# A change to a kernel

A Trainium2 kernel in raw Bass. Each change is traced through the code before it is run; then its result is given, and at the end why.

## The inputs

From the reference program:

~~~python
D_MODEL = 1024
BATCH = 1
SEQ = 256
DEPTH = 1
DEC_BATCH = 1
DEC_SEQ = 2048
PAST_LEN = 128
N_ATTN_HEADS = 4
QK_DIM = 64
V_DIM = 2 * QK_DIM
ATTN_WIDTH = N_ATTN_HEADS * V_DIM
QK_WIDTH = N_ATTN_HEADS * 2 * QK_DIM
N_FOURIER_GROUPS = 4
FOURIER_GROUP_DIM = 128
FOURIER_WIDTH = N_FOURIER_GROUPS * FOURIER_GROUP_DIM
MIX_WIDTH = ATTN_WIDTH + FOURIER_WIDTH
IN_WIDTH = 2 * QK_WIDTH + ATTN_WIDTH + FOURIER_WIDTH
D_FF = -(-8 * D_MODEL // (3 * 256)) * 256
ROPE_THETA = 10000.0
Q_BLOCK = 128
LN_EPS = 1e-5
ALPHA = (2 * DEPTH) ** 0.25
BETA = (8 * DEPTH) ** -0.25
N_MOD = 6
kernel_name = 'hymba_fnet_diffattn_deepnorm_encoder'
_drawn_inputs = setup_inputs
def setup_inputs(seed: int = 0) -> dict:
    key = jax.random.key(seed)
    ks = jax.random.split(key, 24)
    nrm = lambda k, shape, s: jax.random.normal(k, shape, jnp.float32) * s
    w_in = nrm(ks[4], (DEPTH, D_MODEL, IN_WIDTH), D_MODEL ** -0.5)
    v_scale = jnp.concatenate([jnp.ones((2 * QK_WIDTH,), jnp.float32),
                               jnp.full((ATTN_WIDTH,), BETA, jnp.float32),
                               jnp.ones((FOURIER_WIDTH,), jnp.float32)])
    w_in = w_in * v_scale
    return {
        'x_prompt': nrm(ks[0], (BATCH, SEQ, D_MODEL), 1.0),
        'x_sample': nrm(ks[1], (DEC_BATCH, DEC_SEQ, D_MODEL), 1.0),
        'c_prompt': nrm(ks[2], (BATCH, D_MODEL), 1.0),
        'c_sample': nrm(ks[3], (DEC_BATCH, D_MODEL), 1.0),
        'w_ada': nrm(ks[5], (DEPTH, D_MODEL, N_MOD * D_MODEL), 0.1 * D_MODEL ** -0.5),
        'b_ada': nrm(ks[6], (DEPTH, N_MOD * D_MODEL), 0.01),
        'w_in': w_in,
        'lambda_q1': nrm(ks[7], (DEPTH, QK_DIM), 0.1),
        'lambda_k1': nrm(ks[8], (DEPTH, QK_DIM), 0.1),
        'lambda_q2': nrm(ks[9], (DEPTH, QK_DIM), 0.1),
        'lambda_k2': nrm(ks[10], (DEPTH, QK_DIM), 0.1),
        'subln_g': 1.0 + nrm(ks[11], (DEPTH, V_DIM), 0.02),
        'w_fourier': nrm(ks[12], (DEPTH, N_FOURIER_GROUPS, FOURIER_GROUP_DIM, FOURIER_GROUP_DIM), FOURIER_GROUP_DIM ** -0.5),
        'w_out': nrm(ks[13], (DEPTH, MIX_WIDTH, D_MODEL), BETA * MIX_WIDTH ** -0.5),
        'ln1_g': 1.0 + nrm(ks[14], (DEPTH, D_MODEL), 0.02),
        'ln1_b': nrm(ks[15], (DEPTH, D_MODEL), 0.02),
        'w_gate': nrm(ks[16], (DEPTH, D_MODEL, D_FF), BETA * D_MODEL ** -0.5),
        'w_up': nrm(ks[17], (DEPTH, D_MODEL, D_FF), BETA * D_MODEL ** -0.5),
        'w_down': nrm(ks[18], (DEPTH, D_FF, D_MODEL), BETA * D_FF ** -0.5),
        'ln2_g': 1.0 + nrm(ks[19], (DEPTH, D_MODEL), 0.02),
        'ln2_b': nrm(ks[20], (DEPTH, D_MODEL), 0.02),
    }
def setup_inputs(seed=0):
    import zlib
    import numpy as np
    out = dict(_drawn_inputs(seed))
    spreads = {}
    factors = {'lambda_q1': 31.712,
     'lambda_k1': 49.64,
     'lambda_q2': 24.467,
     'lambda_k2': 38.392,
     'subln_g': 61.69,
     'ln1_g': 23.651,
     'ln1_b': 23.459,
     'ln2_g': 23.545,
     'ln2_b': 24.214,
     'w_gate': 4.852,
     'w_up': 4.733,
     'w_down': 4.731}
    for name, (base, spread) in spreads.items():
        noise = np.random.default_rng([zlib.crc32(name.encode()), seed]).standard_normal(out[name].shape)
        drawn = base * np.exp(spread * noise) if base else spread * noise
        out[name] = __import__('jax').numpy.asarray(drawn.astype(out[name].dtype))
    for name, factor in factors.items():
        out[name] = (out[name] * factor).astype(out[name].dtype)
    return out
~~~

## The kernel

This version passes the check below. Parts that the changes do not touch are left out, as marked.

~~~python
from contextlib import ExitStack
import math
import concourse.bass as bass
from concourse import mybir
F32 = mybir.dt.float32
F32R = mybir.dt.float32r
ALU = mybir.AluOpType
ACT = mybir.ActivationFunctionType
AX_X = mybir.AxisListType.X
P = 128
D = 1024
KD = D // P
PROMPT, SAMPLE = 256, 2048
PT, ST = PROMPT // P, SAMPLE // P
NT = PT + ST
HEADS, QK, MAPS = 4, 64, 2
GROUPS = 4
WIDTH = 2048
MOD = 6 * D
# ... lines 20 to 26 left out
SH1, SC1, G1, SH2, SC2, G2 = range(6)
# ... lines 28 to 36 left out
    def sem(self, name):
        self.sems.append(self.nc.alloc_semaphore(f"{self.tag}_{name}"))
        return self.sems[-1]
# ... lines 40 to 68 left out
def project(nc, keep, x, cT, w_ada, b_ada, lam_in, mod_rows, w_in, w_hi, rope, qs_d, ks_d, v_d, up_d, fold_d, b0_d, mid_d, q_landed, k_first, stored):
    with ExitStack() as ctx:
# ... lines 71 to 103 left out
        cols = qk_tp[:, 0, 0, 0:4 * KD].rearrange("p (n r) -> p n r", r=2)
# ... lines 105 to 130 left out
        ORDER = list(range(PT, NT)) + list(range(PT))
# ... lines 132 to 141 left out
        def _(sp):
# ... lines 143 to 167 left out
            def store_qk(t):
                sp.wait_ge(qklo_done, t + 1)
                cols = slice(ORDER[t] * P, (ORDER[t] + 1) * P)
# ... lines 171 to 187 left out
            def piece(n):
# ... lines 189 to 195 left out
                place, landed, _ = raw_piece(n)
                sp.dma_start(place, w_in[k * P:(k + 1) * P, at]).then_inc(landed, 16)
            sp.dma_start(c_in[:], cT).then_inc(c_landed, 16)
            pieces = 0
            for i in range(KD):
# ... lines 201 to 221 left out
                for n in range(pieces, pieces + (0, 0, 1, 2, 2, 2, 2, 1)[i]):
                    piece(n)
                    pieces = n + 1
# ... lines 225 to 253 left out
        def _(act):
# ... lines 255 to 264 left out
            def split_w(n):
                k, at = w_in_piece(n)
                place, landed, use = raw_piece(n)
# ... lines 268 to 352 left out
        def _(pe):
# ... lines 354 to 362 left out
            def products(c, k, slot):
                cols = slice(c * 512, (c + 1) * 512)
# ... lines 365 to 436 left out
        def _(dve):
            half = QK // 2
# ... lines 439 to 461 left out
            def rotate(t, c):
# ... lines 463 to 466 left out
                src = acc[:, c, :].rearrange("p (m d) -> p m d", d=QK)
# ... lines 468 to 613 left out
def ring_order():
    place = {}
# ... lines 616 to 629 left out
def load_queries(sp, w_hi, qs_d, m, landed):
    head, pair = divmod(m, ST // 2)
    cols = slice(PROMPT + pair * 2 * P, PROMPT + (pair + 1) * 2 * P)
# ... lines 633 to 638 left out
def attention(nc, keep, w_hi, q_landed, k_first, left, qs_d, ks_d, v_d, att_d, ahead, up_d, tab_p, w_f, chan):
    with ExitStack() as ctx:
# ... lines 641 to 643 left out
        place = ring_order()
# ... lines 645 to 673 left out
        ring = s.ps("ring", [P, 4, P])
# ... lines 675 to 702 left out
        def _(sp):
# ... lines 704 to 735 left out
            for N in range(LAST_STEP + 1):
# ... lines 737 to 740 left out
                if N == 2 * ST:
                    sp.dma_start(ahead[:, 0, :], up_d[0]).then_inc(ahead_landed, 16)
                    sp.dma_start(ahead[:, 1, :], tab_p[0]).then_inc(ahead_landed, 16)
                    sp.dma_start(ahead[:, 2, :].rearrange("p (g d) -> p g d", g=GROUPS), w_f.rearrange("g p d -> p g d")).then_inc(ahead_landed, 16)
                    sp.dma_start(ahead[:, 3, 0:2 * P].rearrange("p (t c) -> p t c", t=2), chan.rearrange("t p c -> p t c")).then_inc(ahead_landed, 16)
# ... lines 746 to 753 left out
                for m in quads_with(lambda m: turned_in(m) + 3, N):
                    sp.wait_ge(*split_of(m))
                    for part, tile in ((0, f_hi), (1, f_lo)):
                        src = tile[:, m % 2, :].bitcast(F32)
                        if is_prompt(last_of(m)):
                            i = 2 * (last_of(m) - SAMPLE_STEPS)
                            sp.dma_start(att_d[part, i:i + 2].rearrange("h c t -> c h t")[:, :, 0:PROMPT],
                                         src.rearrange("p (h t) -> p h t", h=2)).then_inc(stored[m % 2], 16)
                        else:
                            head, quarter = divmod(m, ST // 4)
                            cols = slice(PROMPT + quarter * 512, PROMPT + (quarter + 1) * 512)
                            sp.dma_start(att_d[part, head][:, cols], src).then_inc(stored[m % 2], 16)
# ... lines 766 to 769 left out
        def _(pe):
# ... lines 771 to 799 left out
            def turn(key, tiles):
                if place[key]:
                    pe.wait_ge(ring_read, place[key])
# ... lines 803 to 811 left out
            def sum_values(m, chunk):
                if chunk == 0:
                    N = last_of(m)
                    pe.wait_ge(ring_read, place[N, w_items(N) - 1] + 1)
# ... lines 816 to 851 left out
        def _(act):
            def take(key):
                act.wait_ge(ring_full, place[key] + 1)
            def store_weights(C, item):
# ... lines 856 to 859 left out
                if is_prompt(C):
                    dst = w_p[:, m % 2, 2 * item:2 * item + 2, :].rearrange("p k (t q) -> p t k q", t=PT)
                    src = ring[:].rearrange("p (t k) q -> p t k q", t=PT)
                else:
                    dst = w[:, m % 2, 4 * item:4 * item + 4, C % 4 * P:(C % 4 + 1) * P]
                    src = ring[:]
                nc.scalar.activation(dst, src, ACT.Copy).then_inc(ring_read, 1)
            def exponential(N, mp, h):
# ... lines 868 to 873 left out
                if is_prompt(N):
                    act.wait_ge(bound_done, quad_of(N) - 1)
                    for i in range(4):
                        cols = slice(i * PROMPT, (i + 1) * PROMPT)
# ... lines 878 to 883 left out
            for N in range(LAST_STEP):
                C = N - 2
                for g in range(4):
                    for m in quads_with(turned_in, N) if g == 0 else ():
                        act.wait_ge(sum_done, m + 1)
                        if m >= 2:
                            act.wait_ge(ring_full, place["y", m - 2] + 1)
                        nc.scalar.activation(o_sum[:, m % 2, :], o[:], ACT.Copy).then_inc(osum_done, 1)
                    for m in quads_with(turned_in, N) if g == 1 else ():
# ... lines 893 to 895 left out
                        nc.scalar.activation(y[:, m % 2, :, :], ring[:], ACT.Copy, scale=keep["lam_scale"][:, 0:1]).then_inc(ring_read, 1)
                    for m in quads_with(lambda m: turned_in(m) + 2, N) if g == 3 else ():
# ... lines 898 to 900 left out
                        nc.scalar.activation(f_raw[:, m % 2, :], ring[:], ACT.Copy, scale=keep["subln_g"][:, 0:1]).then_inc(ring_read, 1)
# ... lines 902 to 907 left out
        def _(pool):
# ... lines 909 to 920 left out
            def squares(m):
                pool.wait_ge(ring_read, place["y", m] + 1)
# ... lines 923 to 925 left out
            def rescale(m):
# ... lines 927 to 932 left out
                if m >= 2:
                    pool.wait_ge(ring_full, place["z", m - 2] + 1)
                nc.gpsimd.tensor_tensor(z[:, slot], y[:, slot], rstd[:, slot].unsqueeze(2).to_broadcast([P, 4, P]),
                                        ALU.mult).then_inc(zs_done, 1)
            def split_out(m):
                pool.wait_ge(ring_read, place["z", m] + 1)
# ... lines 939 to 956 left out
        def _(dve):
# ... lines 958 to 994 left out
            def weigh(B, half):
# ... lines 996 to 1002 left out
                m.then_inc((w_done, w2_done)[half], 1)
            def variance(m):
                slot = m % 2
                if is_late(m):
                    dve.wait_ge(ring_read, place["y", m] + 1)
# ... lines 1008 to 1020 left out
            def split_out(m):
                dve.wait_ge(ring_read, place["z", m] + 1)
# ... lines 1023 to 1052 left out
OPERANDS = 7
# ... lines 1054 to 1062 left out
def fourier_to_end(nc, keep, ahead, x, fold_d, b0_d, mid_d, up_d, tab_p, tab_s, signs, att_d, w_out, mod_rows, ln1_g, ln1_b, x1_d, h7_d,
                   a_d, dn7_d, out_d, w_gu, w_dn, ln2_g, ln2_b, y):
    with ExitStack() as ctx:
# ... lines 1066 to 1068 left out
        plain = s.sb("plain", [P, 17408])
# ... lines 1070 to 1072 left out
        def cut_plain(at, dims, names, **sizes):
            n = math.prod(sizes.values()) * dims
            return plain[:, at:at + n].rearrange(f"p ({names} z) -> p {names} z", **sizes)
# ... lines 1076 to 1131 left out
        BLOCKS, TILES, PARTS = NT // BLOCK_TILES, BLOCK_TILES, FT // 2
        PAIRS = TILES // 2
# ... lines 1134 to 1136 left out
        PHASES = 2 * PARTS * BLOCKS
# ... lines 1138 to 1141 left out
        spare = cut_plain(7168, 512, "i", i=2)
        early = cut(7168, 512, "i", i=8)
        raw, alt = cut_plain(2048, 512, "i h", i=2, h=2), cut_plain(10240, D, "i", i=2)
        io = cut_plain(4096, D, "i", i=2)
        both, less = plain[:, 6144:6656], plain[:, 6656:7168]
        up = cut_plain(7168, HALF, "i c", i=2, c=2)
        sils = [cut_plain(at, HALF, "i c", i=2, c=2) for at in (8704, 12288)]
        dnt, t_new = cut_plain(13824, 512, "i d", i=2, d=2), cut_plain(15872, 512, "n", n=3)
        io2 = ahead[:].rearrange("p (i h) c -> p i (h c)", i=2)
        FIRST_DOWN = OPERANDS * PHASES
        PASS_PAIRS = (4, 3, 4)
        FIRST_PAIR = (0, 4, 7)
        QUEUE = NT // 2
        UNITS = 3 * QUEUE
        STAGE = 7
        W_AT = ((14336, 15360, 16384), (23552, 24576, 25600), (18432, 19456, 26624), (28672, 7168, 8192),
                (29696, 30720, 31744), (33792, 34816, 11264), (12288, 13312, 21504))
        A_AT = (10240, 17408, 27648, 9216, 32768, 20480, 22528)
# ... lines 1160 to 1172 stand in the diff
        raw_landed, io_landed, alt_landed = s.sem("raw_landed"), s.sem("io_landed"), s.sem("alt_landed")
        wsum_done = s.sem("wsum_done")
        whi_done, wlo_done = s.sem("whi_done"), s.sem("wlo_done")
        h_landed = [s.sem(f"h_landed{i}") for i in range(14)]
        hhi_done, hlo_pool, hlo_dve = s.sem("hhi_done"), s.sem("hlo_pool"), s.sem("hlo_dve")
        prod_done, x_done, silu_done = s.sem("prod_done"), s.sem("x_done"), s.sem("silu_done")
        part_taken = s.sem("part_taken")
# ... lines 1180 to 1186 stand in the diff
        a2hi_done, a2lo_done = s.sem("a2hi_done"), s.sem("a2lo_done")
        down_done, first_done, taken = s.sem("down_done"), s.sem("first_done"), s.sem("taken")
        back_landed = [s.sem("back_landed0"), s.sem("back_landed1")]
        out_stored = [s.sem(f"out_stored{i}") for i in range(3)]
        row2_landed, gate2_landed = s.sem("row2_landed"), s.sem("gate2_landed")
        joined, var_done, rstd_done, normed = s.sem("final_done"), s.sem("var_done"), s.sem("rstd_done"), s.sem("normed")
# ... lines 1193 to 1203 left out
        def raw_ready(F):
            sem = {"io": io_landed, "alt": alt_landed, "raw": raw_landed}[place_of(F)]
            return sem, 32 * sum(place_of(f) == place_of(F) for f in range(F + 1))
# ... lines 1207 to 1215 left out
        END = PARTS * BLOCKS - 1
# ... lines 1217 to 1234 left out
        def pass_of(u):
            return u // QUEUE
        def pairs_in(u):
            return PASS_PAIRS[u // QUEUE]
        def piece_at(c, p, t):
            return PIECES.index((c, p, t))
        def piece_free(m):
            c, p, t = PIECES[m]
            if c == 0:
# ... lines 1244 to 1249 stand in the diff
        def piece_low(m):
            vector = piece_on_vector(m)
            return (w2lo_dve if vector else w2lo_pool), sum(piece_on_vector(i) == vector for i in range(m + 1))
        def pieces_of(c, p, ts):
            return [piece_at(c, p, t) for t in ts]
        def w2(p, t):
            at = 1024 * p if t == 3 else W_AT[p][t]
            return rounded[:, at:at + 512], rounded[:, at + 512:at + 1024]
        def a2(p, u):
            hi, lo = (rounded[:, at:at + 512].rearrange("p (t z) -> p t z", z=P) for at in (A_AT[p], A_AT[p] + 512))
            return hi[:, 0:pairs_in(u)], lo[:, 0:pairs_in(u)]
        def a2_raw(p, u):
            return a_in[(OPERANDS * u + p) % SLOTS].rearrange("p (t z) -> p t z", z=P)[:, 0:pairs_in(u)]
# ... lines 1263 to 1265 left out
        def a2_free(p, u):
            return (down_done, OPERANDS * (u - 1) + p + 1) if u else (prod_done, OPERANDS * (PHASES - 1) + A_FREE[p])
        def ring_place(n):
            return 2 + n % 6 if n < 24 else (n - 22) % 8
        def place_read(n):
            before = [m for m in range(max(0, n - 8), n) if ring_place(m) == ring_place(n)]
            if not before:
                return {2: (tp_done, NT - 4), 3: (tp_done, NT - 4), 4: (gated1, NT - 1), 5: (gated1, NT - 1)}.get(
# ... lines 1274 to 1283 left out
        def out_place(u):
            return (u - 2 * QUEUE) % 3 if u >= 2 * QUEUE else u % 2
        def stored_by(u):
            n = u - 2 * QUEUE
            done = 16 * (u // 2 + 1) if n < 0 else 16 * QUEUE * (n % 3 < 2) + 32 * (n // 3 + 1)
# ... lines 1289 to 1296 stand in the diff
            return 2 * (u - 2 * QUEUE) + 1 - c
        def out_row(u, c):
            return outs[out_place(u)][:, c].rearrange("p d z -> p (d z)")
        def low_half(b, j, q):
            vector = q in on_vector(b, j)
            n = sum((p in on_vector(e, i)) == vector for e in range(b + 1) for i in range(OPERANDS) for p in range(PAIRS)
# ... lines 1303 to 1313 left out
        def h_ready(b, c):
            i = c % RINGS[b]
            before = sum(len(range(i, CHUNKS7, RINGS[e])) for e in range(b) if i < RINGS[e])
# ... lines 1317 to 1323 left out
        def _(sp):
# ... lines 1325 to 1346 left out
            def load_gate(g):
                tile = gate if g else gate_p
                sp.dma_start(tile, mod_rows[g:g + 1, G1 * D:(G1 + 1) * D].to_broadcast([P, D])).then_inc(row1_landed, 16)
            def store_operand(t, j, src, done):
                pos = (t - PT) % NT
                dst = h7_d[pos // BLOCK_TILES, j, pos % BLOCK_TILES // 2].rearrange("p (k q) -> p k q", q=P)
                sp.dma_start(dst, src).then_inc(done, 16)
# ... lines 1354 to 1371 left out
            def weights(F):
# ... lines 1373 to 1376 left out
                elif before:
                    sp.wait_ge(wlo_done, OPERANDS * (before[-1] + 1))
# ... lines 1379 to 1385 left out
            def hidden(b, j, q):
# ... lines 1387 to 1389 left out
                elif c == 0 and b == 0:
                    sp.wait_ge(mlo_done, PT + 12)
                    sp.wait_ge(wlo_done, OPERANDS)
                elif c == 4 and b == 0:
                    sp.wait_ge(mlo_done, NT)
                elif c == 6 and b == 0:
                    sp.wait_ge(mixed, GROUPS * 5)
                elif c == 0 and b == 1:
                    sp.wait_ge(wlo_done, OPERANDS * 3)
                elif c == 4 and b == 1:
                    sp.wait_ge(x1_done, NT)
                elif c == 0:
# ... lines 1402 to 1404 left out
            def store_a(G):
                b, part = divmod(G, PARTS)
                def store(p, src):
                    return sp.dma_start(a_d[PAIRS * b:PAIRS * (b + 1), p, :, part, :].rearrange("q p z -> p q z"),
                                        src.rearrange("p (q z) -> p q z", z=P))
                sil, sums = sils[G % 2], [up[:, i, c, :] for i, c in SUM_PLACE]
                for n, p, src in ((1, 0, sil[:, 0, 0, :]), (2, 3, sil[:, 1, 0, :]), (3, 4, sil[:, 1, 1, :])):
                    sp.wait_ge(mult_done, 4 * G + n)
                    store(p, src).then_inc(a_stored[G % 2], 16)
# ... lines 1414 to 1431 left out
            def store_down(t):
                sp.wait_ge(t_done, t + 1)
                for n, src in enumerate((t_new[:, 0, :], t_new[:, 1, :], t_new[:, 2, :], dnt[:, 0, 1, :])):
# ... lines 1435 to 1447 stand in the diff
                if r == 0:
                    sp.wait_ge(tsum_stored, 64 * NT // 2)
                    for i in range(2):
                        sp.wait_ge(a_stored[i], 64 * (END // 2 - i))
                    sp.wait_ge(s_stored, 48 * (END - 1))
                elif r == 4:
                    for done in low_halves(BLOCKS - 1):
                        sp.wait_ge(*done)
                elif r >= SLOTS:
                    sp.wait_ge(a2lo_done, r - SLOTS + 1)
                if u == QUEUE and p == 0:
                    for i in range(2):
                        sp.wait_ge(a_stored[i], 64 * (END // 2 + 1 - i))
                    sp.wait_ge(s_stored, 48 * (END + 1))
                k, n = FIRST_PAIR[c], pairs_in(u)
                sp.dma_start(a_in[r % SLOTS][:, 0:n * P], a_d[q, p, :, k:k + n, :].rearrange("p t z -> p (t z)")).then_inc(
                    a2_landed[r % SLOTS], 16)
            def store_out(u):
                c, q = divmod(u, QUEUE)
                sp.wait_ge(joined, 2 * (u + 1))
                sp.dma_start(out_d[c, q], outs[out_place(u)][:].rearrange("p c d z -> p (c d z)")).then_inc(stored_by(u)[0], 16)
            def load_back(u):
                c, q = divmod(u, QUEUE)
                if u < 2:
                    sp.wait_ge(wlo_done, OPERANDS * PHASES)
                    for i in range(2):
                        sp.wait_ge(a_stored[i], 64 * (END // 2 + 1 - i))
                        sp.wait_ge(x1_stored[i], 16 * NT // 2)
                    sp.wait_ge(s_stored, 48 * (END + 1))
                elif u < 2 * QUEUE + 2:
                    sp.wait_ge(joined, 2 * (u - 1))
                else:
                    sp.wait_ge(var_done, 2 * (u - 2 * QUEUE - 1))
                if c:
                    sp.wait_ge(*stored_by(u - QUEUE))
                    sp.dma_start(back[u % 2][:].rearrange("p c z -> p (c z)"), out_d[c - 1, q]).then_inc(back_landed[u % 2], 16)
# ... lines 1484 to 1494 stand in the diff
                sp.dma_start(norm_g, ln2_g.to_broadcast([P, D])).then_inc(row2_landed, 16)
                sp.dma_start(norm_b, ln2_b.to_broadcast([P, D])).then_inc(row2_landed, 16)
            def finish(u):
                for c in (1, 0):
                    n = tile_number(u, c)
                    sp.wait_ge(*((y_pool, n - NT + 5) if NT - 5 < n < NT - 2 else (y_done, n + 1 if n < NT - 4 else n - 1)))
                    sp.dma_start(y[FFN_ORDER[2 * (u - 2 * QUEUE) + c]], out_row(u, c)).then_inc(stored_by(u)[0], 16)
# ... lines 1502 to 1505 left out
            for i in range(2, CHUNKS):
# ... lines 1507 to 1509 left out
                if i == 8:
# ... lines 1511 to 1513 left out
                    sp.dma_start(norm1_b, ln1_b.to_broadcast([P, D])).then_inc(row1_landed, 16)
# ... lines 1515 to 1522 left out
            sp.dma_start(norm1_g, ln1_g.to_broadcast([P, D])).then_inc(row1_landed, 16)
# ... lines 1524 to 1559 left out
            def step(b, part, G):
# ... lines 1561 to 1566 left out
                if closes(b, part):
                    for c in range(RINGS[b + 1], 2 * PAIRS + RINGS[b + 1]):
                        hidden(b + 1, c // PAIRS, c % PAIRS)
# ... lines 1570 to 1580 stand in the diff
                    store_sums(NT - 2)
                if t is not None:
                    store_down(t)
                if closes(b, part):
                    for c in range(2 * PAIRS + RINGS[b + 1], CHUNKS7):
                        hidden(b + 1, c // PAIRS, c % PAIRS)
                store_a(G)
                if G < END:
                    weights(2 * G + 4)
# ... lines 1590 to 1613 stand in the diff
                sp.wait_ge(*stored_by(UNITS - 1 - i))
        @block.scalar
        def _(act):
            def split_chunk(i):
# ... lines 1618 to 1621 left out
                nc.scalar.activation(tab_hi[:, i % 2, :], tab_raw[i % 3], ACT.Copy).then_inc(tabhi_done, 1)
# ... lines 1623 to 1626 left out
                nc.scalar.activation(op_hi[:, i % 3, :], op_raw[i % 3], ACT.Copy).then_inc(ophi_done, 1)
            def split_wo(k):
                act.wait_ge(wo_landed[k % 2], 16 * (k // 2 + 1))
                nc.scalar.activation(wo_hi[:, k, :], wo_raw[:, k % 2, :], ACT.Copy).then_inc(wo_hi_done, 1)
            def split_sums(part):
# ... lines 1632 to 1634 left out
                for g in range(GROUPS):
                    nc.scalar.activation(sum_hi[:, g, :], bank[:, first_bank(part) + g, :], ACT.Copy).then_inc(shi_done, 1)
            def take_direct(part):
                for g in range(GROUPS):
# ... lines 1639 to 1641 left out
                    nc.scalar.activation(direct[:, g, :], bank[:, first_bank(part) + g, :], ACT.Copy).then_inc(direct_done, 1)
            def split_m(t):
# ... lines 1644 to 1648 left out
                nc.scalar.activation(m_hi[:, t % 2, HEADS:, :], f_of(t), ACT.Copy).then_inc(mhi_done, 1)
# ... lines 1650 to 1678 left out
            def split_w(F, j):
# ... lines 1680 to 1689 left out
                nc.scalar.activation(w_hi[:, j, :], operand(F, j), ACT.Copy).then_inc(whi_done, 1)
            def split_h(b, j):
                if b and j > 1:
                    act.wait_ge(prod_done, OPERANDS * (2 * PARTS * b - 1) + j - 1)
                elif b > 1:
                    act.wait_ge(prod_done, OPERANDS * 2 * PARTS * (b - 1))
                elif b:
# ... lines 1697 to 1699 left out
                elif j > 4:
                    act.wait_ge(acc_done, NT)
                elif j:
                    act.wait_ge(wo_used, (3, 4, 6, 7)[j - 1])
                for q in range(PAIRS):
                    act.wait_ge(*h_ready(b, PAIRS * j + q))
                    src = h_in(b, PAIRS * j + q).rearrange("p (k t) -> p k t", t=P)
                    nc.scalar.activation(h_hi(b, j)[:, :, q * P:(q + 1) * P], src, ACT.Copy).then_inc(hhi_done, 1)
            def copy_first(F, dst):
                act.wait_ge(prod_done, OPERANDS * F + 1)
                nc.scalar.activation(dst, part_bank(F, 0), ACT.Copy).then_inc(x_done, 1)
            def first_of_gate(G):
                if G > 1:
                    act.wait_ge(a_stored[G % 2], 64 * (G // 2))
                elif G:
# ... lines 1715 to 1719 left out
            def silu(G, i, c):
                act.wait_ge(part_taken, (OPERANDS - 1) * 2 * G + 3 + A_ORDER.index((i, c)))
                tile = sils[G % 2][:, i, c, :]
# ... lines 1723 to 1731 stand in the diff
                nc.scalar.activation(a2(p, u)[0], a2_raw(p, u), ACT.Copy).then_inc(a2hi_done, 1)
            def first_of_unit(u):
# ... lines 1734 to 1739 stand in the diff
                    for done in pieces_read():
                        act.wait_ge(*done)
                else:
                    act.wait_ge(*stored_by(u - 3))
                nc.scalar.activation(outs[out_place(u)][:, 0, 0, :], out_bank(OPERANDS * u), ACT.Copy).then_inc(first_done, 1)
            def moments(u, c):
                n = tile_number(u, c)
                tile, at, unused = out_row(u, c), mv[:, n % 4, :], back[u % 2][:, c, :]
                act.wait_ge(joined, 2 * (2 * QUEUE) + n + 1)
                nc.scalar.activation(unused, tile, ACT.Copy, accum_out=at[:, 0:1])
                act.drain()
                nc.scalar.activation(at[:, 4:5], at[:, 0:1], ACT.Copy, scale=-1.0 / D)
                act.drain()
                nc.scalar.activation(unused, tile, ACT.Square, bias=at[:, 4:5], accum_out=at[:, 1:2]).then_inc(var_done, 1)
            def normalise(u, c):
# ... lines 1755 to 1757 left out
                if u == UNITS - 1:
                    nc.scalar.activation(at[:, 5:6], at[:, 4:5], ACT.Copy, scale=at[:, 3:4])
                    act.drain()
                nc.scalar.activation(tile, tile, ACT.Identity, bias=at[:, 5:6], scale=at[:, 3:4]).then_inc(normed, 1)
            for i in range(CHUNKS):
                split_chunk(i)
                if i == 0:
                    act.wait_ge(chan_done, 1)
                    for tr in range(2):
                        nc.scalar.activation(chan_hi[:, tr, :], bank[:, 4 + tr, :], ACT.Copy).then_inc(chi_done, 1)
                if i == 1:
                    act.wait_ge(small_landed, 16 * 3)
                    nc.scalar.activation(across, across_raw, ACT.Copy).then_inc(signs_done, 1)
                    nc.scalar.activation(b0_hi, b0_raw, ACT.Copy).then_inc(b0hi_done, 1)
                    act.wait_ge(mid_summed, 1)
                    nc.scalar.activation(mid_hi[:], bank[:, 6, 0:2 * GROUPS].rearrange("p (g c) -> p g c", c=2), ACT.Copy).then_inc(midhi_done, 1)
# ... lines 1774 to 1776 left out
                if i == last_chunk(PROMPT_SET) + 4:
                    for g in range(GROUPS):
                        act.wait_ge(mixed, g + 1)
                        nc.scalar.activation(f_p[:, g, :], bank[:, g, 0:PROMPT], ACT.Copy).then_inc(fp_done, 1)
# ... lines 1781 to 1807 left out
            def step(b, part, G):
# ... lines 1809 to 1828 left out
                for j in range(OPERANDS):
# ... lines 1830 to 1833 left out
                    if G < END:
# ... lines 1835 to 1845 left out
            for u in range(UNITS):
                c = pass_of(u)
                for j in range(OPERANDS):
                    if j == 0:
                        first_of_unit(u)
                    if u + 1 < UNITS:
                        split_a2(u + 1, j)
# ... lines 1853 to 1859 stand in the diff
                            moments(u - 1, 1 - j)
                        if j in (3, 4):
                            normalise(u - 1, 4 - j)
            for c in (1, 0):
                normalise(UNITS - 1, c)
        @block.gpsimd
        def _(pool):
# ... lines 1867 to 1901 left out
            def split_w(F, j):
                pool.wait_ge(whi_done, OPERANDS * F + j + 1)
                nc.gpsimd.tensor_tensor(w_lo[:, j, :], operand(F, j), w_hi[:, j, :].bitcast(F32), ALU.subtract).then_inc(wlo_done, 1)
            def split_h(b, j):
                for q in range(PAIRS):
# ... lines 1907 to 1910 left out
                    src = h_in(b, PAIRS * j + q).rearrange("p (k t) -> p k t", t=P)
                    cols = slice(q * P, (q + 1) * P)
                    nc.gpsimd.tensor_tensor(h_lo(b, j)[:, :, cols], src, h_hi(b, j)[:, :, cols].bitcast(F32), ALU.subtract).then_inc(hlo_pool, 1)
            def split_piece(m):
# ... lines 1915 to 1921 stand in the diff
                nc.gpsimd.tensor_tensor(lo, a2_raw(p, u), hi.bitcast(F32), ALU.subtract).then_inc(a2lo_done, 1)
            def rstd(u, c):
# ... lines 1924 to 1950 left out
            for t in range(NT - 1):
                if 2 <= t + 1 < NT:
                    split_m(t + 1)
                for j in {14: (0, 1, 2, 3), 15: (4, 5, 6)}.get(t, ()):
# ... lines 1955 to 1967 left out
            def step(b, part, G):
# ... lines 1969 to 1973 left out
                for j in range(OPERANDS):
                    if G < END:
# ... lines 1976 to 1989 left out
            for u in range(UNITS):
                c = pass_of(u)
                for j in range(OPERANDS):
                    if u + 1 < UNITS:
# ... lines 1994 to 2000 stand in the diff
            for c in (1, 0):
                scale_and_shift2(UNITS - 2, c)
            for c in (1, 0):
                last_rstd(UNITS - 1, c)
        @block.tensor
        def _(pe):
# ... lines 2007 to 2036 left out
            def channels(dst, tr, g, hi, lo, start, stop):
                rows = slice(g * P, (g + 1) * P)
                nc.tensor.matmul(dst, chan_hi[:, tr, rows], hi, start=start, stop=False)
                nc.tensor.matmul(dst, chan_hi[:, tr, rows], lo, start=False, stop=False)
                return nc.tensor.matmul(dst, chan_lo[:, tr, rows], hi, start=False, stop=stop)
            def mix_channels(part):
                for g in range(GROUPS):
                    pe.wait_ge(slo_done, GROUPS * (part + 1) + g + 1)
                    if part == PROMPT_SET:
                        for tr in range(2):
                            cols = slice(tr * PROMPT, (tr + 1) * PROMPT)
# ... lines 2048 to 2063 left out
            def products(t, half):
# ... lines 2065 to 2073 left out
                for k in range(4 * half, 4 * half + 4):
                    if t == 0:
                        pe.wait_ge(wo_lo_done, k + 1)
                    for c in range(2):
                        cols = slice(c * 512, (c + 1) * 512)
# ... lines 2079 to 2118 left out
            def phase(b, part, F):
                for j in range(OPERANDS):
# ... lines 2121 to 2126 left out
                    pe.wait_ge(wlo_done, OPERANDS * F + j + 1)
# ... lines 2128 to 2135 left out
                    for k in range(4):
                        cols = slice(k * P, (k + 1) * P)
# ... lines 2138 to 2141 left out
            def unit(u):
                c, n = pass_of(u), pairs_in(u)
                for p in range(OPERANDS):
                    at = OPERANDS * u + p
                    if u % QUEUE == 0:
                        for t in range(n):
                            pe.wait_ge(*piece_low(piece_at(c, p, t)))
# ... lines 2149 to 2151 left out
                    hi, lo = a2(p, u)
# ... lines 2153 to 2165 left out
        def _(dve):
# ... lines 2167 to 2248 left out
            def sums_w(F):
                dve.wait_ge(*raw_ready(F))
                if F:
                    dve.wait_ge(wlo_done, OPERANDS * F)
# ... lines 2253 to 2257 left out
            def last_sum_w(F):
                less = sums_of(F)[1]
                dve.wait_ge(wlo_done, OPERANDS * F + 2)
                nc.vector.tensor_tensor(less, raw_block(F, 0, 1), less, ALU.subtract).then_inc(wsum_done, 1)
            def split_h(b, j):
                for q in on_vector(b, j):
                    r = chunk_of(b, j, q)
                    dve.wait_ge(hhi_done, r + 1)
                    src = h_in(b, PAIRS * j + q).rearrange("p (k t) -> p k t", t=P)
                    cols = slice(q * P, (q + 1) * P)
                    nc.vector.tensor_tensor(h_lo(b, j)[:, :, cols], src, h_hi(b, j)[:, :, cols].bitcast(F32), ALU.subtract).then_inc(hlo_dve, 1)
# ... lines 2269 to 2304 left out
                tile = sils[G % 2][:, i, c, :]
                nc.vector.tensor_tensor(tile, tile, up[:, i, c, :], ALU.mult).then_inc(mult_done, 1)
            def split_piece(m):
# ... lines 2308 to 2314 stand in the diff
                dve.drain()
                nc.vector.tensor_tensor(s3, a11, a21, ALU.subtract).then_inc(asum_done, 1)
                dve.drain()
# ... lines 2318 to 2322 left out
            def take_product(u, p):
                tile = outs[out_place(u)]
                c11, c12, c21, c22 = (tile[:, c, d, :] for c in range(2) for d in range(2))
                src = out_bank(OPERANDS * u + p)
# ... lines 2327 to 2329 left out
                if p == 5:
                    nc.vector.tensor_tensor(c22, c22, src, ALU.add)
                dst, first = ((c12, c11), (c22, c12), (c11, c11), (c21, c22), (c12, c12), (c12, c12))[p - 1]
                nc.vector.tensor_tensor(dst, first, src, ALU.add).then_inc(taken, 1)
                dve.drain()
# ... lines 2335 to 2343 stand in the diff
                else:
                    nc.vector.scalar_tensor_tensor(tile, back[u % 2][:, c, :], ALPHA, tile, ALU.mult, ALU.add).then_inc(joined, 1)
# ... lines 2346 to 2350 left out
                dve.drain()
                nc.vector.tensor_tensor(tile, tile, norm_b, ALU.add).then_inc(y_done, 1)
# ... lines 2353 to 2362 stand in the diff
                nc.vector.bn_stats(stats2[:, c, d, :], half)
            def variance(u, c):
# ... lines 2365 to 2514 left out
def layer(nc, a):
    def scratch(name, shape, dt=F32):
        return nc.dram_tensor(name, shape, dt, kind="Internal").ap()
    mod_rows = scratch("scr_mod_rows", [2, MOD])
# ... lines 2519 to 2539 left out
        keep["ahead"] = ahead = s.sb("ahead", [P, 4, 512])
# ... lines 2541 to 2614 left out
~~~

## The check

Each version is built for the chip and then run in the instruction-level simulator with its race detector on. The run must end, and the outputs must be finite and agree with the reference within bounds. A version can fail by a data race, a semaphore race, a deadlock, NaN or inf, wrong values, a read of memory that it has not written, or a refusal by the build. The simulator fills memory that was never written with NaN and refuses most reads of bytes that still belong to an earlier tile.

## Change 1, to the kernel above

~~~diff
--- before.py
+++ after.py
@@ -1160,13 +1160,14 @@
         W_FREE = ((0, 0, 0, 2), (0, 0, 0, 4), (2, 2, 1, 6), (2, 3, 3, 7), (4, 4, 4, 3), (5, 5, 6, 5), (7, 7, 7, 7))
         A_FREE = (0, 1, 2, 3, 5, 6, 7)
         PIECES = [(c, p, t) for c, ts in ((0, (0, 1, 2, 3)), (1, (0, 1, 2)), (2, (3,)), (2, (0, 1, 2))) for p in range(OPERANDS) for t in ts]
-        stage = cut_plain(13824, 512, "i", i=STAGE)
-        a_in = [plain[:, at + i * 512:at + (i + 1) * 512] for at in (0, 4096) for i in range(4)] + [ahead[:, i, :] for i in range(4)]
+        FIRST_PLACES, FIRST_PIECES = 11, 4 * OPERANDS
+        stage = [plain[:, at:at + 512] for at in (*range(13824, 17408, 512), *range(10240, 12288, 512))]
+        a_in = [plain[:, at + i * 512:at + (i + 1) * 512] for at in (0, 4096) for i in range(4)] + [ahead[:, i, :] for i in range(2)]
         SLOTS = len(a_in)
         SUM_PLACE = ((1, 1), (0, 1), (1, 0))
         outs = [cut_plain(at, 512, "c d", c=2, d=2) for at in (2048, 10240, 15360)]
         back = [cut_plain(at, D, "c", c=2) for at in (6144, 8192)]
-        gate2 = plain[:, 12288:12288 + D]
+        gate2, gate2_p = plain[:, 12288:12288 + D], ahead[:, 2:4, :].rearrange("p h c -> p (h c)")
         norm_g, norm_b = (plain[:, 13312 + i * D:13312 + (i + 1) * D] for i in range(2))
         mv = s.sb("mv", [P, 4, 7])
         stats2 = mv1
@@ -1180,7 +1181,7 @@
         mult_done = s.sem("mult_done")
         a_stored = [s.sem("a_stored0"), s.sem("a_stored1")]
         dnt_landed, t_done, t_stored = s.sem("dnt_landed"), s.sem("t_done"), s.sem("t_stored")
-        stage_landed = [s.sem(f"stage_landed{i}") for i in range(STAGE)]
+        stage_landed = [s.sem(f"stage_landed{i}") for i in range(FIRST_PLACES)]
         w2hi_done, w2lo_pool, w2lo_dve = s.sem("w2hi_done"), s.sem("w2lo_pool"), s.sem("w2lo_dve")
         asum_done, s_stored = s.sem("asum_done"), s.sem("s_stored")
         a2_landed = [s.sem(f"a2_landed{i}") for i in range(SLOTS)]
@@ -1244,6 +1245,12 @@
                 return prod_done, OPERANDS * (PHASES - 1) + W_FREE[p][t]
             last = QUEUE - 1 if c == 1 or t == 3 else 2 * QUEUE - 1
             return down_done, OPERANDS * last + p + 1
+        def piece_place(m):
+            return m % FIRST_PLACES if m < FIRST_PIECES else (m - FIRST_PIECES) % STAGE
+        def piece_use(m):
+            return sum(piece_place(i) == piece_place(m) for i in range(m + 1))
+        def piece_freed_by(m):
+            return [i for i in range(m) if piece_place(i) == piece_place(m)][-1:]
         def piece_on_vector(m):
             c, p, t = PIECES[m]
             return t < 2 or (c == 0 and t == 2 and p % 2 == 1)
@@ -1289,8 +1296,8 @@
             return out_stored[out_place(u)], done
         def back_ready(u):
             return back_landed[u % 2], 16 * sum(2 if v < QUEUE else 1 for v in range(u % 2, u + 1, 2))
-        def gate2_ready(u):
-            return gate2_landed, 16 * (2 * pass_of(u) + 1 + (u % QUEUE == QUEUE - 1))
+        def gate2_of(u):
+            return gate2_p if u % QUEUE == QUEUE - 1 else gate2
         def pieces_read():
             return [piece_low(len(PIECES) - 1), piece_low(len(PIECES) - 2)]
         def tile_number(u, c):
@@ -1435,13 +1442,15 @@
                     sp.dma_start(dn7_d[t, n], src).then_inc(t_stored, 16)
             def load_piece(m):
                 c, p, t = PIECES[m]
-                if m >= STAGE:
-                    sp.wait_ge(*piece_low(m - STAGE))
-                elif m == 0:
+                for i in piece_freed_by(m):
+                    sp.wait_ge(*piece_low(i))
+                if m == 0:
                     sp.wait_ge(t_stored, 64 * PARTS)
+                if m == STAGE:
+                    sp.wait_ge(wlo_done, OPERANDS * (PHASES - 1))
                 k = FIRST_PAIR[c] + t
                 src = w_dn[k][:, {0: 0, 3: D, 6: D + 512}[p]:][:, 0:512] if p in (0, 3, 6) else dn7_d[k, (1, 2, 4, 5).index(p)]
-                sp.dma_start(stage[:, m % STAGE, :], src).then_inc(stage_landed[m % STAGE], 16)
+                sp.dma_start(stage[piece_place(m)], src).then_inc(stage_landed[piece_place(m)], 16)
             def load_a(r):
                 u, p = divmod(r, OPERANDS)
                 c, q = divmod(u, QUEUE)
@@ -1484,11 +1493,9 @@
                 else:
                     for i in range(2):
                         sp.dma_start(back[u % 2][:, i, :], x1_d[FFN_ORDER[2 * q + i]]).then_inc(back_landed[u % 2], 16)
-            def load_gate2(u):
-                if u:
-                    sp.wait_ge(joined, 2 * u)
-                row = int(u % QUEUE != QUEUE - 1)
-                sp.dma_start(gate2, mod_rows[row:row + 1, G2 * D:(G2 + 1) * D].to_broadcast([P, D])).then_inc(gate2_landed, 16)
+            def load_gate2():
+                for row, place in ((1, gate2), (0, gate2_p)):
+                    sp.dma_start(place, mod_rows[row:row + 1, G2 * D:(G2 + 1) * D].to_broadcast([P, D])).then_inc(gate2_landed, 16)
             def rows_of_the_norm():
                 for done in pieces_read():
                     sp.wait_ge(*done)
@@ -1570,11 +1577,11 @@
                 if G < END:
                     weights(2 * G + 3)
                 else:
-                    for m in range(STAGE):
+                    for m in range(FIRST_PLACES):
                         load_piece(m)
                     for r in range(SLOTS):
                         load_a(r)
-                    for m in range(STAGE, 4 * OPERANDS):
+                    for m in range(FIRST_PLACES, 4 * OPERANDS):
                         load_piece(m)
                 if G == 1:
                     store_h2(NT - 1)
@@ -1590,24 +1597,29 @@
             parts(step, 1)
             pieces = 4 * OPERANDS
             load_back(0)
-            load_gate2(0)
+            load_gate2()
             for u in range(UNITS):
                 for r in range(SLOTS + OPERANDS * u, min(SLOTS + OPERANDS * (u + 1), OPERANDS * UNITS)):
                     load_a(r)
+                changes = u in (QUEUE - 1, 2 * QUEUE - 1)
+                if changes:
+                    for n in range(4):
+                        load_piece(pieces)
+                        pieces += 1
                 if 0 < u <= 2 * QUEUE:
                     store_out(u - 1)
-                if u and u % QUEUE in (0, QUEUE - 1):
-                    load_gate2(u)
-                if u + 1 < UNITS:
+                if u + 1 < UNITS and not changes:
                     load_back(u + 1)
                 if u == 2 * QUEUE:
                     rows_of_the_norm()
                 if u > 2 * QUEUE + 1:
                     finish(u - 2)
-                for n in range({QUEUE - 2: STAGE, QUEUE - 1: 3 * OPERANDS - STAGE, QUEUE: OPERANDS,
-                                2 * QUEUE - 2: STAGE, 2 * QUEUE - 1: 3 * OPERANDS - STAGE}.get(u, 0)):
+                for n in range({QUEUE - 2: STAGE, QUEUE - 1: 3 * OPERANDS - STAGE - 4, QUEUE: OPERANDS,
+                                2 * QUEUE - 2: STAGE, 2 * QUEUE - 1: 3 * OPERANDS - STAGE - 4}.get(u, 0)):
                     load_piece(pieces)
                     pieces += 1
+                if changes:
+                    load_back(u + 1)
             finish(UNITS - 2)
             finish(UNITS - 1)
             for i in range(3):
@@ -1723,9 +1735,9 @@
                 nc.scalar.activation(tile, tile, ACT.Silu).then_inc(silu_done, 1)
             def split_piece(m):
                 c, p, t = PIECES[m]
-                act.wait_ge(stage_landed[m % STAGE], 16 * (m // STAGE + 1))
+                act.wait_ge(stage_landed[piece_place(m)], 16 * piece_use(m))
                 act.wait_ge(*piece_free(m))
-                nc.scalar.activation(w2(p, t)[0], stage[:, m % STAGE, :], ACT.Copy).then_inc(w2hi_done, 1)
+                nc.scalar.activation(w2(p, t)[0], stage[piece_place(m)], ACT.Copy).then_inc(w2hi_done, 1)
             def split_a2(u, p):
                 act.wait_ge(*a2_ready(p, u))
                 act.wait_ge(*a2_free(p, u))
@@ -1734,6 +1746,8 @@
                 act.wait_ge(down_done, OPERANDS * u + 1)
                 if u < 2:
                     act.wait_ge(wlo_done, OPERANDS * PHASES)
+                    for m in (FIRST_PIECES - 1, FIRST_PIECES - 2):
+                        act.wait_ge(*piece_low(m))
                 elif u < 2 * QUEUE + 2:
                     act.wait_ge(*stored_by(u - 2))
                 elif u == 2 * QUEUE + 2:
@@ -1853,7 +1867,7 @@
                     if c < 2 and u % QUEUE == QUEUE - 1:
                         for m in pieces_of(c + 1, j, (0, 1, 2)):
                             split_piece(m)
-                    if u == QUEUE + 1 + j:
+                    if u == QUEUE + 1 + j // 2:
                         split_piece(piece_at(2, j, 3))
                     if u > 2 * QUEUE:
                         if j in (0, 1):
@@ -1915,7 +1929,7 @@
                 c, p, t = PIECES[m]
                 pool.wait_ge(w2hi_done, m + 1)
                 hi, lo = w2(p, t)
-                nc.gpsimd.tensor_tensor(lo, stage[:, m % STAGE, :], hi.bitcast(F32), ALU.subtract).then_inc(w2lo_pool, 1)
+                nc.gpsimd.tensor_tensor(lo, stage[piece_place(m)], hi.bitcast(F32), ALU.subtract).then_inc(w2lo_pool, 1)
             def split_a2(u, p):
                 pool.wait_ge(a2hi_done, OPERANDS * u + p + 1)
                 hi, lo = a2(p, u)
@@ -1994,7 +2008,7 @@
                         split_a2(u + 1, j)
                     if c < 2 and u % QUEUE == QUEUE - 1:
                         split_piece(piece_at(c + 1, j, 2))
-                    if u == QUEUE + 1 + j:
+                    if u == QUEUE + 1 + j // 2:
                         split_piece(piece_at(2, j, 3))
                     if u > 2 * QUEUE and j in (1, 2):
                         rstd(u - 1, 2 - j)
@@ -2308,7 +2322,7 @@
                 c, p, t = PIECES[m]
                 dve.wait_ge(w2hi_done, m + 1)
                 hi, lo = w2(p, t)
-                nc.vector.tensor_tensor(lo, stage[:, m % STAGE, :], hi.bitcast(F32), ALU.subtract).then_inc(w2lo_dve, 1)
+                nc.vector.tensor_tensor(lo, stage[piece_place(m)], hi.bitcast(F32), ALU.subtract).then_inc(w2lo_dve, 1)
             def sums_a(G):
                 a11, a21, a12, a22 = (sils[G % 2][:, i, c, :] for i, c in ((0, 0), (0, 1), (1, 0), (1, 1)))
                 s3, s2, s4 = (up[:, i, c, :] for i, c in SUM_PLACE)
@@ -2335,9 +2349,9 @@
             def join(u, c):
                 if c:
                     dve.wait_ge(*back_ready(u))
-                    dve.wait_ge(*gate2_ready(u))
+                    dve.wait_ge(gate2_landed, 32)
                 tile = out_row(u, c)
-                nc.vector.tensor_tensor(tile, tile, gate2, ALU.mult)
+                nc.vector.tensor_tensor(tile, tile, gate2_of(u), ALU.mult)
                 dve.drain()
                 if pass_of(u):
                     nc.vector.tensor_tensor(tile, tile, back[u % 2][:, c, :], ALU.add).then_inc(joined, 1)
@@ -2353,10 +2367,10 @@
             def join_half(u, c, d):
                 if (c, d) == (0, 0):
                     dve.wait_ge(*back_ready(u))
-                    dve.wait_ge(*gate2_ready(u))
+                    dve.wait_ge(gate2_landed, 32)
                 half = outs[out_place(u)][:, c, d, :]
                 cols = slice(d * 512, (d + 1) * 512)
-                nc.vector.tensor_tensor(half, half, gate2[:, cols], ALU.mult)
+                nc.vector.tensor_tensor(half, half, gate2_of(u)[:, cols], ALU.mult)
                 dve.drain()
                 nc.vector.tensor_tensor(half, half, back[u % 2][:, c, cols], ALU.add).then_inc(joined, 1)
                 dve.drain()
~~~

### Trace

1. The diff, in order.
   - `stage` becomes a list of 11 places. `a_in` and SLOTS go from 12 to 10. `gate2_p` takes `ahead[:, 2:4]`.
   - `stage_landed` has 11 semaphores.
   - `piece_place`, `piece_use` and `piece_freed_by` are new. `gate2_of` replaces `gate2_ready`.
   - `load_piece` has new waits. `load_gate2` loads both rows once.
   - In step END, SP loads 11 pieces before the `a` operands.
   - The SP unit loop moves pieces, `store_out` and `load_back`.
   - ACT `split_piece` uses the new counts, and `first_of_unit` gains two waits.
   - ACT and Pool split (2,j,3) at `QUEUE + 1 + j // 2`. Pool and DVE read the new places. Both joins wait for 32.

2. Sizes. D_FF is 2816, so PARTS is 11. `sils` at 8704 and 12288 after `up` at 7168 give HALF = 384, so PAIRS = 3, BLOCK_TILES = 6, BLOCKS = 3, PHASES = 66, END = 32 and QUEUE = 9. `range(13824, 17408, 512)` gives 7 places and `range(10240, 12288, 512)` gives 4, so FIRST_PLACES = 11 matches. Each slice is [P, 512] inside the 17408 columns of `plain`.

3. Do landing counts match the reused places? For m = 0, 11, 22, 28 the place is 0 and `piece_use` is 1, 2, 3, 4, so piece 28 waits for 64. Piece 34 is at place 6 after 6 and 17, its third use, and waits for 48. Each load waits for `piece_low` of the last user (28 after 22, 34 after 17, 35 after 28), and low halves follow `w2hi_done`, so both reads are over. At most one DMA per place semaphore is in flight. The counts agree.

4. What else lives at 10240..12288? `alt` (raw weights) before, and `outs[1]` after. Piece 7 waits for `wlo_done, OPERANDS * (PHASES - 1)` = 455, so F = 0..64 have been split. Those splits consume the DVE sums too, because the sum operands are among the seven. This frees `alt` if its last user is F = 64. F = 65 must then be in `raw`. `place_of` is left out, so the printed lines do not decide that parity. `weights` uses the same form of wait, `OPERANDS * (before[-1] + 1)`, which for `before[-1]` = 64 is exactly 455. The question stays a residual risk.

5. Can the 455 wait hang SP? It is met in step 32, after `weights(65)` was issued in step 31 and `store_a(31)` at its end. Nothing still to be issued by SP feeds the splitting of F = 64. The old code also blocked SP here, on lows up to piece 20, while the new one needs lows only up to 16 for pieces 11..27. No cycle shows.

6. `outs[1]` is first written at u = 1. Place 7 is block (0,0), written by ACT; its last piece, 18 = (0,4,2), has even p and goes to Pool. Place 8 is block (0,1), last piece 19 = (0,4,3), Pool. Places 9 and 10 hold 20 and 21, t = 0 and 1, on DVE.
   ACT's new waits are for pieces 27 and 26, both on Pool, so they cover 18 and 19. They do not cover DVE, but ACT writes only (0,0). DVE itself writes the other three blocks after its own reads, with the `dve.drain()` that ends each `take_product` of unit 0 between them, and block (0,1) is formed from (0,0), which needs ACT's `first_done`. The exact DVE wait is left out. ACT's reads of 20 and 21 precede DVE's through `w2hi_done`. Missing the vector count is harmless here.

7. Could `first_of_unit(0)` wait for a piece that ACT splits later? Inside the unit loop ACT splits only c + 1 and (2,j,3). Pass-0 pieces therefore lie ahead of the loop, in left-out lines. Their `piece_free` thresholds reach `prod_done` 455 + 7, all of the last phase. No self-wait appears.

8. Operands. At SP trip u, loads reach r = 7u + 16, covering unit u + 1 (last r = 7u + 13). The wait `r - SLOTS + 1` reaches 7u + 7, the low of (u, 6), issued in trip u - 1. At u = 0, r = 10..16 wait for 1..7, split before the loop. `a2_raw` and the landed list use SLOTS, while `a2_ready` is left out. Ten slots suffice.

9. Trip u = 8: `load_a` runs to r = 72, then pieces 35..38 wait for lows of 28..31. ACT splits 28..30 at j = 0 and 31 at j = 1 of unit 8. That needs `stored_by(6)`, issued in trip 7; `load_back(8)` also came in trip 7. `store_out(7)` follows; its completion is first needed by `first_of_unit(9)`. Pieces 39..48 wait for lows 32..41, reached by j = 4. `load_back(9)` comes last and waits for joined 16 and the store of unit 0; unit 9's join is its first reader. No cycle.

10. Trip u = 17 is alike: 56..62 were loaded in trip 16, 63..66 wait for 56..59, and `load_back(17)` came in trip 16. Totals 28 + 7 + 14 + 7 + 7 + 14 = 77 equal the length of PIECES (28 + 21 + 7 + 21).

11. Earlier splitting of (2,j,3), m = 49 + j: j = 0,1 at u = 10, then 11, 12, and j = 6 at 13. ACT and Pool use the same condition, and t = 3 is never on DVE. The order by m stays. `piece_free` is `down_done` 56 + j + 1, and pass 1 uses only three pairs, so the t = 3 weights are idle. The loads were issued in trip 9. This closes.

12. Gates. `u % QUEUE == QUEUE - 1` picked row 0 before, and now picks `gate2_p`, loaded with row 0. Two DMAs give 32, and the joins wait for the full 32; the Trainium skill's DMA page says only the full count shows that all data landed. `ahead[2:4]` was slots 10 and 11 and now has no slot user. Its load follows SP's waits for the last low halves and `load_back(0)`'s waits. `gate2` at 12288..13312 follows the full `a_stored` waits over `sils[1]`, and stops below the norm rows. Both are fp32 SBUF [P, 1024] operands, legal for VectorE.

13. Late overlays: `outs[2]` at 15360 and the norm rows at 13312 meet stage places 0..6 only, guarded by `pieces_read`. There the last two pieces are t = 2 on Pool and t = 1 on DVE, covering both engines. Semaphores grow by four and shrink by two; the total is not printable from these lines.

14. Weighing. No fault follows from the printed lines. The riskiest new access is the DMA of piece 7 into `alt`'s columns, closed by `wlo_done` at 455 provided F = 65 is in `raw`. Should that parity be otherwise, a data race would come first. The forecast is that the version will pass.

Verdict before the run: it passes the check (chance of passing: 83 in 100).

### Result

The version failed with a data race.

~~~text
RaceCondition: Single-core race (core 0)
WRITE(tail_plain) without proper synchronization with prior op WRITE(tail_plain) that updates tail_alt_landed to 1008, but this WRITE only waited on tail_alt_landed >= 992 since its last clear or decrement (18 increments before that are not counted). Both are SDMA packets (numbered per (queue, engine) ring, over the whole run, in the order their producers registered them): prior is packets on HWDGE queue of SP (qSPDynamicHW) engines 0,1,2,3,4,5,6,7,8,9,10,11,12,13,14,15 (#1088 on engine 0); current is packets on HWDGE queue of SP (qSPDynamicHW) engines 0,1,2,3,4,5,6,7,8,9,10,11,12,13,14,15 (#1 [cut]
Prior Instruction I-12219 :  SP DMACopy wait:S[tail_wlo_done]>=455 out=[dt.float32@tail_plain_set+10240:[[17408, 128], [1, 1024]]] in=[dt.float32@in_w_gu_set:[[2048, 128], [1, 1024]]] queue=qSPDynamicHW mode=Copy oob_is_err=True cce_op=AluOpType.bypass single_packet=False ant_dge_precooked=True  update:S[tail_alt_landed]+=16
Current Instruction I-12230 :  SP DMACopy wait:S[tail_wlo_done]>=455 out=[dt.float32@tail_plain_set+10240:[[17408, 128], [1, 512]]] in=[dt.float32@scr_dn7_d_set+786432:[[512, 128], [1, 512]]] queue=qSPDynamicHW mode=Copy oob_is_err=True cce_op=AluOpType.bypass single_packet=False ant_dge_precooked=True  update:S[tail_stage_landed7]+=16
~~~

## Trying a fix

I-12219 loads weights into `alt` (10240) and takes `tail_alt_landed` to 1008; I-12230 loads piece 7 into columns 10240..10752, knowing only 992. The message's end is cut. Step 31 ends with `weights(2 * G + 4)`, F = 66, one past the last phase. Its 455 is OPERANDS * (64 + 1), so F = 64 likely used `alt` before it; source offset 0 fits part 0. Two DMAs of 16 give 1024 after 992. No printed reader needs F = 66. Piece 7's new `wlo_done` wait shows that F = 64 was split, not that this later load landed. The new `stage` columns set the fault off. SP must wait for both DMAs before piece 7. Waiting there also covers places 8 to 10 and leaves any unseen count of `alt_landed` unchanged.

~~~diff
--- before.py
+++ after.py
@@ -1449,4 +1449,5 @@
                 if m == STAGE:
                     sp.wait_ge(wlo_done, OPERANDS * (PHASES - 1))
+                    sp.wait_ge(alt_landed, 32 * sum(place_of(f) == "alt" for f in range(PHASES + 1)))
                 k = FIRST_PAIR[c] + t
                 src = w_dn[k][:, {0: 0, 3: D, 6: D + 512}[p]:][:, 0:512] if p in (0, 3, 6) else dn7_d[k, (1, 2, 4, 5).index(p)]
~~~

The added count should be 1024, reached only when both halves of the extra load have landed, so pieces 7 to 10 are written after it. The DMAs are already issued on SP and need nothing later, so the wait should not hang. The risk is `place_of`, which is left out: a higher count would stall, and a left-out reader of F = 66 would race. Later overlays of pieces, operands and outputs have not been tested either. Chance of passing: 77 in 100.

The patched version passed the check.

The run confirms that waiting for the `alt` landings orders piece 7 behind the stray load; the patched version was not run on a chip. It cures the race. It keeps a load that no printed line uses, and SP now waits for those bytes. The other place to mend is the guard `if G < END:` before `weights(2 * G + 4)`. The 455 on I-12219 fits F = 64 as the previous user of `alt`, but `place_of` and most of `weights` are left out. Dropping the load rests on no left-out line reading F = 66.

## Why change 1 failed

The deciding rule is that a wait on a consumer's count does not by itself show that a load which that consumer never read has landed, while a DMA's own full semaphore count shows that its bytes have landed. By the Trainium skill's DMA page, DMAs on one engine and queue are not ordered in their writes, so on a chip the stray gate/up weights could overwrite part of the piece; not run.

Before the change no stage place lay in these columns. `outs[1]` came much later, likely ordered by waits on later SP loads, whose strongly ordered increments follow earlier writes of each engine.

The trace in hindsight. Step 4 asked the right question about 10240..12288 but assumed that the last load into `alt` was one that is split, and spent its doubt on whether F = 65 sits in `raw`. Step 14's condition "provided F = 65 is in `raw`" was likely met, and therefore not the one that mattered. The step was wrong that the access is closed under it: the load of F = 66 stays open at 455. It was also wrong that no fault follows from the printed lines, since the loop that issues this load is printed.

Step 5 went wrong beside it: it named `weights(65)` and `store_a(31)` as the end of trip 31 and stopped before the next two printed lines, `if G < END:` and `weights(2 * G + 4)`. With step 2's own END = 32 and PHASES = 66, G = 31 passes the guard and gives a phase past the last.

The recounts of places, slots, piece lows and gate landings in steps 3 and 8 to 12 hold.

To carry over. When a change gives a prefetch buffer's bytes to a new DMA, run the prefetch loop's last trip by hand and check for a load past the final phase, because a wait on the consumer's count does not show that an unconsumed load has landed.
